# A change to a kernel

A Trainium2 kernel in raw Bass. Each change is traced through the code before it is run; then its result is given, and at the end why.

## The inputs

From the reference program:

~~~python
D_MODEL = 1024
BATCH = 1
SEQ = 256
DEPTH = 2
RET_HEADS = 4
RET_QK_DIM = 128
RET_V_DIM = 256
RET_CHUNK = 128
SB_HEADS = 8
SB_HEAD_DIM = 128
SB_BLOCK = 128
D_FF = 4 * D_MODEL
ROPE_BASE = 10000.0
NORM_EPS = 1e-6
GN_EPS = 1e-5
RET_QK = RET_HEADS * RET_QK_DIM
RET_V = RET_HEADS * RET_V_DIM
SB_W = SB_HEADS * SB_HEAD_DIM
IN_SIZES = (RET_QK, RET_QK, RET_V, RET_V, SB_W, SB_W, SB_W, D_MODEL, D_MODEL)
D_IN = RET_QK * 2 + RET_V * 2 + SB_W * 3 + D_MODEL * 2
DEPTH_2 = 1
D_MIX = D_MODEL
POOL_WINDOWS = (2, 4, 8, 16)
POOL_GROUPS = len(POOL_WINDOWS)
POOL_CH = 64
POOL_WIDTH = POOL_GROUPS * POOL_CH
MAX_WIN = max(POOL_WINDOWS)
HGRN_WIDTH = D_MIX - POOL_WIDTH
HGRN_HEAD_DIM = 128
HGRN_HEADS = HGRN_WIDTH // HGRN_HEAD_DIM
CHUNK = 64
D_FF_2 = 4 * D_MODEL
RMS_EPS = 1e-5
IN_WIDTH = POOL_WIDTH + 4 * HGRN_WIDTH
_drawn_inputs = setup_inputs
def setup_inputs(seed=0):
    out = dict(first_inputs(seed))
    for name, value in second_inputs(seed + 1).items():
        if name != "x":
            out[name + "_2"] = value
    return out
def setup_inputs(seed=0):
    import zlib
    import numpy as np
    out = dict(_drawn_inputs(seed))
    spreads = {}
    factors = {'hgrn_norm_g_2': 2.67}
    for name, (base, spread) in spreads.items():
        noise = np.random.default_rng([zlib.crc32(name.encode()), seed]).standard_normal(out[name].shape)
        drawn = base * np.exp(spread * noise) if base else spread * noise
        out[name] = __import__('jax').numpy.asarray(drawn.astype(out[name].dtype))
    for name, factor in factors.items():
        out[name] = (out[name] * factor).astype(out[name].dtype)
    return out
~~~

## The kernel

This version passes the check below. Parts that the changes do not touch are left out, as marked.

~~~python
import math
from contextlib import ExitStack
import numpy as np
import concourse.bass as bass
from concourse import mybir
F32 = mybir.dt.float32
F32R = mybir.dt.float32r
U32 = mybir.dt.uint32
# ... lines 9 to 14 stand in the diff
TILES = T // P
KT = D // P
DEPTH = 2
HALF = 512
RET_H, SB_H, HG_H = 4, 8, 6
CAUSAL = T + P
# ... lines 21 to 38 left out
class Place:
    def __init__(self, fixed, *terms):
        self.fixed = fixed + sum(reg * stride for reg, stride in terms if isinstance(reg, int))
        self.terms = tuple(t for t in terms if not isinstance(t[0], int))
    def __add__(self, n):
        return Place(self.fixed + n, *self.terms)
    def slot(self, n):
        assert all(stride % n == 0 for _, stride in self.terms)
        return self.fixed % n
    def count(self, more=0, per=1):
        v = self.fixed // per + more
        for reg, stride in self.terms:
            v = reg * (stride // per) + v
        return v
def constants():
# ... lines 54 to 60 left out
    decay = np.zeros((P, RET_H, CAUSAL), f)
    for h in range(RET_H):
# ... lines 63 to 66 left out
    before = (s < t).astype(f)
# ... lines 68 to 80 left out
def build(nc, x, w_in, p_ret, p_sb, w_out, w_up, w_down, g_mix, g_mlp, g_final, norm_mix_g_2, w_in_2, pool_w_2,
# ... lines 82 to 84 left out
    with ctx:
# ... lines 86 to 89 left out
        def place(name, shape, dtype, offset=None):
            size = int(np.prod(shape[1:])) * mybir.dt.size(dtype)
            if offset is None:
                offset = at[0]
                at[0] += -(-size // 32) * 32
            assert offset + size <= SLAB, (name, offset + size - SLAB)
            return nc.alloc_sbuf_tensor_at(name, shape, dtype, offset=base + offset)
# ... lines 97 to 102 left out
        xs = place("xs", [P, TILES, D], F32)
        hT = place("hT", [P, KT, 2 * T], F32R)
        gain = place("gain", [P, 2, D], F32)
        htok_at = at[0]
        htok = place("htok", [P, TILES, D], F32)
# ... lines 108 to 111 left out
        row_sumsq = place("row_sumsq", [P, 2], F32)
        row_scale = place("row_scale", [P, 2], F32)
        row_bias = place("row_bias", [P, 2], F32)
        meansq = place("meansq", [P, 2], F32)
        rstd = place("rstd", [P, 2], F32)
        powers = place("powers", [P, 2], F32)
# ... lines 118 to 123 stand in the diff
        later, ones = sq_r[:, 2, :], sq_r[:, 3, :]
        rope_c = place("rope_c", [P, 2, T], F32)
        levels_c = place("levels_c", [P, MASKED, CHUNK], F32)
        hcol = place("hcol", [P, 8, HG_H], F32)
        pool_w = place("pool_w", [P, 2, P], F32)
        mix_c_at = at[0]
        decay_c = place("decay_c", [P, RET_H, CAUSAL], F32)
# ... lines 131 to 135 left out
        sbv = place("sbv", [P, TILES, D], F32)
        ret_at = at[0]
        retqkv = place("retqkv", [P, RET_H, 4, T], F32)
        retT = place("retT", [P, RET_H * 2, 2 * T], F32R, ret_at)
        u_at = at[0]
        gr = place("gr", [P, KT, T], F32)
        squares_at = at[0]
        gates = place("gates", [P, 2, KT, T], F32)
        zs = place("zs", [P, 2, CAUSAL], F32, htok_at)
        soft = place("soft", [P, 2, CAUSAL], F32, htok_at + 2 * CAUSAL * 4)
        logw = place("logw", [P, 2, CAUSAL], F32)
        wts = place("wts", [P, 2, CAUSAL], F32)
        rs = place("rs", [P, CAUSAL], F32)
        y_at = at[0]
        ry = place("ry", [P, 2, 2, T], F32)
        rest_hi = place("rest_hi", [P, 2, CAUSAL], F32R, at[0])
        rest_lo = place("rest_lo", [P, 2, CAUSAL], F32R, htok_at)
# ... lines 153 to 159 stand in the diff
        us = place("us", [P, 2, T], F32, y_at)
        junk = place("junk", [P, 2, HALF], F32, y_at)
        usq = place("usq", [P, 2, T], F32, y_at + 2 * T * 4)
        wide = place("wide", [P, TILES, D], F32, squares_at)
        wide_sq = place("wide_sq", [P, TILES, D], F32, squares_at + TILES * D * 4)
        counts_c = place("counts_c", [P, 2, T], F32, htok_at)
# ... lines 166 to 183 left out
        hv = place("hv", [P, TILES, HG_H * P], F32)
        st = place("st", [P, HG_H * TILES, P], F32)
# ... lines 186 to 190 left out
        ps = ctx.enter_context(nc.psum_tensor("ps", [P, 8, HALF], F32))
        def sem(name):
            return ctx.enter_context(nc.semaphore(name))
        raw_in = [sem(f"raw_in{i}") for i in range(SLOTS)]
        hi_ready = sem("hi_ready")
        lo_ready = sem("lo_ready")
        piece_used = sem("piece_used")
        pair_act = sem("pair_act")
        pair_free = sem("pair_free")
        consts_in, masks_in = sem("consts_in"), sem("masks_in")
        x_in = [sem("x_in0"), sem("x_in1")]
        ident_in = sem("ident_in")
        gain_in = [sem("gain_in0"), sem("gain_in1")]
        small_set = sem("small_set")
        x_ready, row_gained = sem("x_ready"), sem("row_gained")
        sq_ready = sem("sq_ready")
        wide_ready, wide_sq_ready, wide_step = (sem(n) for n in ("wide_ready", "wide_sq_ready", "wide_step"))
        mean_ready = sem("mean_ready")
        rstd_ready = sem("rstd_ready")
        h_ready = sem("h_ready")
        h_hi, h_lo, row_sq, row_mean, row_ready = (sem(n) for n in ("h_hi", "h_lo", "row_sq", "row_mean", "row_ready"))
        h_turned = sem("h_turned")
        out_full = sem("out_full")
        down_full = sem("down_full")
        z_full, z_masked, z_abs, sb_exp, softplus, log_beta, neg_log_rest = (
            sem(n) for n in ("z_full", "z_masked", "z_abs", "sb_exp", "softplus", "log_beta", "neg_log_rest"))
        after_full, log_weight, weight_exp, sb_out, sb_hi, sb_lo = (
            sem(n) for n in ("after_full", "log_weight", "weight_exp", "sb_out", "sb_hi", "sb_lo"))
# ... lines 219 to 227 stand in the diff
            sem(n) for n in ("gate_clamped", "gate_exp", "gate_soft", "gate_max", "gate_sig", "gate_done"))
        branch_a, branch_b, merged, merged_hi, merged_lo = (
            sem(n) for n in ("branch_a", "branch_b", "merged", "merged_hi", "merged_lo"))
        u_squared, u_hi, u_lo = (sem(n) for n in ("u_squared", "u_hi", "u_lo"))
        consts2_in, cols_in, pads_zero, pool_w_zero, pool_w_in = (
            sem(n) for n in ("consts2_in", "cols_in", "pads_zero", "pool_w_zero", "pool_w_in"))
        lb_step, pool_step, pool_full, pool_hi = (
            sem(n) for n in ("lb_step", "pool_step", "pool_full", "pool_hi"))
        f_clamped, f_exp, f_soft, f_sig, f_k, f_done, span_done = (
            sem(n) for n in ("f_clamped", "f_exp", "f_soft", "f_sig", "f_k", "f_done", "span_done"))
        silu_clamped, silu_exp, silu_soft, silu_sig, silu_done, g_scaled = (
            sem(n) for n in ("silu_clamped", "silu_exp", "silu_soft", "silu_sig", "silu_done", "g_scaled"))
        q_ready, k_even, k_odd, pairs_full, placed_dve, placed_act = (
            sem(n) for n in ("q_ready", "k_even", "k_odd", "pairs_full", "placed_dve", "placed_act"))
        o_full, o_copied, o_squared, o_mean, o_log, o_rstd, o_normed, o_gated, o_hi, y_lo = (
            sem(n) for n in ("o_full", "o_copied", "o_squared", "o_mean", "o_log", "o_rstd", "o_normed", "o_gated",
                             "o_hi", "y_lo"))
        out_sent = sem("out_sent")
        block = ctx.enter_context(nc.Block())
        MIXER = [(name, i) for name, n in (("sbv", 4), ("sbq", 4), ("sbk", 4), ("rq", 2), ("rk", 2),
# ... lines 248 to 254 left out
        def mixer_use(k):
            return sum(1 for name, i in MIXER[:k] if name not in ("sbv", "rv") or i % 2)
# ... lines 257 to 261 left out
        GATES = {"rg": 0, "ga": 4, "gb": 8}
        def stages(k):
            todo = []
            for name, at_piece in (("sb_after", 9), ("sb_out", 11), ("sb_rest", 8), ("sb_logs", 7), ("sb_scores", 6)):
                for p in range(SB_H // 2):
                    if k == at_piece + 3 * p:
# ... lines 268 to 274 stand in the diff
            return todo
        def mixer2_piece(k):
            for name, n in (("f", 3), ("q", 3), ("pool", 1), ("v", 3), ("g", 3), ("wout", 4)):
                if k < n:
                    return name, k
                k -= n
# ... lines 281 to 289 left out
        def other(n, odd):
            m = LEVELS[n]
            b = spans[n][:, :, :].rearrange("p h (b two) -> p (h b) two", two=2)[:, :, odd:odd + 1]
            return b.to_broadcast([P, HG_H * T // (2 * m), m])
# ... lines 294 to 296 left out
        def _(sp):
            def piece_in(piece, source):
                sp.wait_ge(piece_used, piece.count(1))
                s = piece.slot(SLOTS)
                d = raw[:, s, :].rearrange("p (k c) -> p k c", k=source.shape[1])
                sp.dma_start(d, source).then_inc(raw_in[s], 16)
            def gain_load(n, source, read=None):
                sp.wait_ge(*(read or (h_ready, n.count(1) * 4)))
                sp.dma_start(gain[:, n.slot(2), :], source.partition_broadcast(P)).then_inc(gain_in[n.slot(2)], 16)
            def across(w, column):
                return w.rearrange("(k p) c -> p k c", p=P)[:, :, column:column + 256]
            def along(w, row, column):
                return w.rearrange("(k p) c -> p k c", p=P)[:, row:row + 4, column:column + HALF]
# ... lines 310 to 330 left out
            for L in range(DEPTH):
                for k in range(MIX_PIECES):
                    kind, i = mixer_piece(k)
                    piece = Place(k, (L, LAYER_PIECES))
                    column = {"rq": 0, "rk": 512, "rv": 1024, "rg": 2048, "sbq": 3072, "sbk": 4096, "sbv": 5120,
                              "ga": 6144, "gb": 7168}.get(kind)
                    if kind in ("sbv", "rv"):
                        source = along(w_in[L], 4 * (i % 2), column + HALF * (i // 2))
# ... lines 339 to 390 left out
            sp.wait_ge(out_sent, 16 * 2 * TILES)
        @block.tensor
        def _(pe):
            def mm(o, lhsT, rhs, start, stop):
                return pe.matmul(o, lhsT, rhs, start=start, stop=stop)
# ... lines 396 to 399 left out
            def across(piece, use, moving, between=None):
                hi, lo = split_ready(piece)
                pe.wait_ge(pair_free, use.count(1))
                for m in range(2):
                    bank = ps[:, 2 * use.slot(2) + m, :]
# ... lines 405 to 422 left out
            def hi_products(piece, use, t):
                pe.wait_ge(hi_ready, piece.count(1) * 2)
                if t == 0:
                    pe.wait_ge(pair_free, use.count(1))
                tokens = slice(t * P, (t + 1) * P)
                for m in range(2):
                    bank = ps[:, 2 * use.slot(2) + m, :].rearrange("p (s t) -> p s t", s=2)
# ... lines 430 to 433 left out
            def lo_products(piece, use):
                pe.wait_ge(lo_ready, piece.count(1))
                for m in range(2):
                    bank = ps[:, 2 * use.slot(2) + m, T:2 * T]
# ... lines 438 to 488 left out
            def out_products(piece, i, t, moving):
                hi, lo = split_ready(piece)
                for k in range(4):
                    w = slice(k * HALF, (k + 1) * HALF)
# ... lines 493 to 495 left out
            def out_piece(piece, i, moving=hT):
                for t in range(TILES):
# ... lines 498 to 506 left out
            def causal(bank, lhs0, lhs1, rhs):
                mm(bank[:, 0:T], lhs0, rhs, True, True)
                return mm(bank[:, T:CAUSAL], lhs1, rhs[:, P:T], True, True)
            pe.wait_ge(ident_in, 16)
            for L in range(DEPTH):
# ... lines 512 to 514 left out
                def stage(name, i):
                    pair, head = Place(i, (L, SB_H // 2)), Place(i, (L, RET_H))
                    if name == "sb_scores":
                        pe.wait_ge(pair_free, use_of("sbk", i, L).count(3))
# ... lines 519 to 522 left out
                    elif name == "sb_after":
# ... lines 524 to 527 left out
                        for j in range(2):
                            bank = ps[:, 6 + j, :]
                            hi, lo = rest_hi[:, j, :], rest_lo[:, j, :]
                            mm(bank[:, 0:T], later, hi[:, 0:T], True, False)
                            mm(bank[:, 0:T], later, lo[:, 0:T], False, False)
                            mm(bank[:, P:T], ones, hi[:, T:CAUSAL], False, False)
                            mm(bank[:, P:T], ones, lo[:, T:CAUSAL], False, True)
                            mm(bank[:, T:CAUSAL], later, hi[:, T:CAUSAL], True, False)
                            last = mm(bank[:, T:CAUSAL], later, lo[:, T:CAUSAL], False, True)
                        last.then_inc(after_full, 1)
                    elif name == "sb_out":
                        pe.wait_ge(weight_exp, pair.count(1))
                        pe.wait_ge(pair_free, use_of("sbv", 2 * (i // 2), L).count(3))
                        for j in range(2):
                            o = ps[:, 6, j * T:(j + 1) * T]
                            c = (2 * i + j) * P
                            mm(o, sbv[:, 0, c:c + P], wts[:, j, 0:T], True, False)
                            last = mm(o[:, P:T], sbv[:, 1, c:c + P], wts[:, j, T:CAUSAL], False, True)
                        last.then_inc(sb_out, 1)
                    elif name == "ret_scores":
                        pe.wait_ge(rope_done, Place(1, (L, 2)).count(1))
                        if i:
                            pe.wait_ge(ret_decayed, head.count(0))
                        k = retqkv[:, i, 1, :]
# ... lines 552 to 570 stand in the diff
                    piece = Place(k, (L, LAYER_PIECES))
                    use = Place(mixer_use(k), (L, LAYER_USES))
                    if kind in ("sbv", "rv"):
                        def products(j, t, half):
                            hi, lo = split_ready(piece + j)
                            row = i % 2 + j
                            for kk in (2 * half, 2 * half + 1):
                                w = slice(kk * HALF, (kk + 1) * HALF)
                                last = three(ps[:, 2 * use.slot(2) + t, :], hT[:, 4 * row + kk, :], t, hi[:, w], lo[:, w],
                                             row == 0 and kk == 0, row == 1 and kk == 3)
                            return last
                        if i % 2 == 0:
                            pe.wait_ge(pair_free, use.count(1))
# ... lines 584 to 599 left out
                        elif k > 1:
                            for t in range(TILES):
# ... lines 602 to 612 left out
                    else:
                        if kind == "pret":
                            pe.wait_ge(ret_lo, Place(RET_H - 1, (L, RET_H)).count(1))
# ... lines 616 to 629 left out
            def joined(piece, use, between):
                hi, lo = split_ready(piece)
                pe.wait_ge(pair_free, use.count(1))
# ... lines 633 to 674 left out
            def slot(n):
                for kind, i in PAIR_SLOTS.get(n, ()):
                    if kind == "out":
                        pe.wait_ge(placed_act, CROSS - MASKED + 1)
                        for r in range(DIAGS):
                            for j in range(2):
                                h = 2 * r + j
                                o, c = ps[:, 4 + r, j * T:(j + 1) * T], slice(h * P, (h + 1) * P)
                                mm(o[:, 0:P], hv[:, 0, c], st[:, 2 * h, :], True, True)
                                mm(o[:, P:T], hv[:, 0, c], cross[:, h, :], True, False)
                                last = mm(o[:, P:T], hv[:, 1, c], st[:, 2 * h + 1, :], False, True)
                            last.then_inc(o_full, 1)
                    elif kind == "mean":
                        pe.wait_ge(pool_step, 9)
                        pe.wait_ge(pool_w_in, 16 * len(WINDOWS))
                        for b in range(2):
                            last = mm(ps[:, 7, b * T:(b + 1) * T], pool_w[:, b, :], pmix[:, b, :], True, True)
                        last.then_inc(pool_full, 1)
                        for r in range(DIAGS):
                            pe.wait_ge(o_copied, r + 1)
                            pe.wait_ge(o_squared, r + 1)
                            mm(ps[:, 4 + r, :], mean_w, o_square[:, 2 * r:2 * r + 2, :], True, True).then_inc(o_mean, 1)
                    else:
                        pairs(kind, i)
            for k in range(MIX2_PIECES):
                kind, i = mixer2_piece(k)
                piece, use = Place(first + k), Place(use0 + k)
                if kind == "v":
                    hi, lo = split_ready(piece)
                    pe.wait_ge(pair_free, use.count(1))
# ... lines 705 to 724 left out
        def _(act):
            def convert(piece):
                s = piece.slot(SLOTS)
                act.wait_ge(raw_in[s], piece.count(1, SLOTS) * 16)
                for half in HALVES:
                    act.activation(w_hi[:, s, half], raw[:, s, half], ACT.Copy).then_inc(hi_ready, 1)
            def carry_cross(piece, use):
                act.wait_ge(piece_used, piece.count(SLOTS + 1))
                b = 2 * use.slot(2)
                act.activation(carry[:, use.slot(2), :, :], ps[:, b:b + 2, T:2 * T], ACT.Copy).then_inc(pair_act, 1)
# ... lines 735 to 741 left out
            def turned_hi(h, t, c):
                act.wait_ge(h_turned, h.count(0) * 4 + (2 * t + c + 1))
                act.activation(hT[:, 4 * c:4 * c + 4, t * P:(t + 1) * P],
                               ps[:, token_bank(t, c), :].rearrange("p (k c) -> p k c", c=P),
                               ACT.Copy).then_inc(h_hi, 1)
# ... lines 747 to 775 left out
            for L in range(DEPTH):
# ... lines 777 to 792 left out
                def stage(name, i):
                    pair, head = Place(i, (L, SB_H // 2)), Place(i, (L, RET_H))
# ... lines 795 to 799 left out
                    elif name == "sb_rest":
                        act.wait_ge(neg_log_rest, pair.count(1))
                        act.activation(rest_hi[:, :, :], zs[:, :, :], ACT.Copy).then_inc(rest_rounded, 1)
# ... lines 803 to 805 left out
                    elif name == "sb_out":
                        act.wait_ge(sb_out, pair.count(1))
                        act.activation(sbT[:, 2 * i:2 * i + 2, 0:T],
                                       ps[:, 6, :].rearrange("p (j t) -> p j t", j=2), ACT.Copy).then_inc(sb_hi, 1)
                    elif name == "rotate":
                        act.wait_ge(pair_free, use_of("rk", 1, L).count(3))
                        act.wait_ge(rest_split, Place(3, (L, SB_H // 2)).count(1))
                        if i:
                            act.wait_ge(rope_done, Place(0, (L, 2)).count(1))
                        swapped = ry[:, :, :, :].rearrange("p a e t -> p (a e) t")
                        act.activation(swapped[0:P // 2], retqkv[P // 2:P, :, i, :], ACT.Copy)
# ... lines 817 to 829 stand in the diff
                        act.wait_ge(ret_log, head.count(1))
                        act.activation(rrstd[:, :], rrstd[:, :], ACT.Exp, scale=-0.5).then_inc(ret_rstd, 1)
                for k in range(MIX_PIECES):
                    kind, i = mixer_piece(k)
                    piece = Place(k, (L, LAYER_PIECES))
                    use = Place(mixer_use(k), (L, LAYER_USES))
                    if kind in ("sbv", "rv"):
                        if i % 2 == 1:
                            act.wait_ge(piece_used, piece.count(SLOTS + 1))
                            b = ps[:, 2 * use.slot(2), :]
                            if kind == "sbv":
# ... lines 841 to 848 stand in the diff
                        convert(piece + AHEAD)
                    gate = Place(GATES.get(kind, 0) + i, (L, 12))
                    if kind in ("rg", "ga", "gb"):
                        act.wait_ge(gate_clamped, gate.count(1))
                        act.activation(gtmp[:, :, :], gtmp[:, :, :], ACT.Exp, scale=-1.0).then_inc(gate_exp, 1)
                        act.wait_ge(gate_exp, gate.count(1))
# ... lines 855 to 866 left out
            def wide_square(t, c):
                q = slice(c * HALF, (c + 1) * HALF)
                act.wait_ge(wide_ready, 2 * t + c + 1)
                act.activation(wide_sq[:, t, q], wide[:, t, q], ACT.Square, scale=D ** -0.5,
# ... lines 871 to 883 left out
            for t in range(TILES):
                act.wait_ge(rstd_ready, 2 * 2 + (t + 1))
                act.activation(xs[:, t, :], wide[:, t, :], ACT.Copy, scale=rstd[:, t:t + 1]).then_inc(x_ready, 2)
            def taken(piece, use, o, width=T):
                act.wait_ge(piece_used, piece.count(SLOTS + 1))
                b = 2 * use.slot(2)
                act.activation(o, ps[:, b:b + 2, 0:width], ACT.Copy).then_inc(pair_act, 1)
# ... lines 891 to 910 left out
            def gate_scale(i):
                act.wait_ge(silu_done, DIAGS + i + 1)
                for h in (2 * i, 2 * i + 1):
                    act.activation(hg[:, h, :], hg[:, h, :], ACT.Copy, scale=hcol[:, HNORM, h:h + 1]).then_inc(g_scaled, 1)
            def carry_keys(n):
# ... lines 916 to 923 left out
                if n == CROSS - 1:
                    act.activation(k_cross[:, :, m:P], k_level(n)[:, :, m:P], ACT.Copy).then_inc(k_odd, 1)
                else:
                    act.activation(blocks(k_level(n + 1), m, 1), blocks(k_level(n), m, 1), ACT.Copy).then_inc(k_odd, 1)
            def put(n):
                act.wait_ge(pairs_full, DIAGS + n + 1)
                o = ps[:, pair_bank(n):pair_bank(n) + 2, :].rearrange("p b c -> p (b c)")[:, 0:HG_H * P]
                if n == CROSS:
                    act.activation(cross[:, :, :], o.rearrange("p (h c) -> p h c", c=P), ACT.Copy).then_inc(placed_act, 1)
# ... lines 933 to 941 left out
            for k in range(MIX2_PIECES):
# ... lines 943 to 953 left out
                if k == 11:
                    for r in range(DIAGS):
                        act.wait_ge(o_full, r + 1)
                        o = ps[:, 4 + r, :].rearrange("p (h t) -> p h t", h=2)
                        act.activation(o_square[:, 2 * r:2 * r + 2, :], o, ACT.Square).then_inc(o_squared, 1)
# ... lines 959 to 1003 left out
                for r in {11: (0,), 12: (1, 2)}.get(k, ()):
                    act.wait_ge(o_gated, r + 1)
                    act.activation(yT[:, 2 + 2 * r:4 + 2 * r, 0:T], ho[:, 2 * r:2 * r + 2, :],
                                   ACT.Copy).then_inc(o_hi, 1)
# ... lines 1008 to 1011 left out
        def _(pool):
            def scales(m, eps, arriving=False):
                for t in range(TILES):
                    c = slice(t, t + 1)
                    if arriving:
                        pool.wait_ge(x_in[t], 16)
                        pool.sem_inc(x_ready, 2)
                    pool.wait_ge(sq_ready, m.count(0) * 4 + 2 * (t + 1))
                    pool.tensor_scalar(meansq[:, c], sumsq[:, 2 * t:2 * t + 1], sumsq[:, 2 * t + 1:2 * t + 2], eps,
                                       ALU.add, ALU.add).then_inc(mean_ready, 1)
                    pool.wait_ge(mean_ready, m.count(0) * 2 + (t + 1))
                    pool.tensor_tensor(rstd[:, c], meansq[:, c], powers[:, 0:1], ALU.pow).then_inc(rstd_ready, 1)
            def mlp(stage, eps):
                for t in range(TILES):
                    c = slice(t, t + 1)
                    pool.wait_ge(row_sq, stage.count(0) * 2 + (t + 1))
                    pool.tensor_tensor(row_sumsq[:, c], row_sumsq[:, c], eps, ALU.add).then_inc(row_mean, 1)
# ... lines 1029 to 1038 left out
            pool.sem_inc(piece_used, SLOTS)
            pool.sem_inc(pair_free, 2)
            pool.sem_inc(h_ready, 8)
            for L in range(DEPTH):
                scales(Place(L), NORM_EPS, arriving=not L)
                for k in range(MIX_PIECES):
                    kind, i = mixer_piece(k)
                    if k == 20 and L == 1:
                        lbs = [hcol[:, r, :] for r in (LB_LOGIT, LB_EXP, LB, ONE_LESS)]
                        pool.wait_ge(cols_in, 64)
                        pool.tensor_tensor(lbs[1], lbs[0], lbs[0], ALU.subtract).then_inc(lb_step, 1)
                        pool.wait_ge(lb_step, 3)
                        pool.tensor_tensor(hcol[:, LB_P, :], lbs[1], hcol[:, LB_INV, :], ALU.mult).then_inc(lb_step, 1)
                        pool.wait_ge(lb_step, 4)
                        pool.tensor_tensor(lbs[2], hcol[:, LB_P, :], hcol[:, LB_P, :], ALU.subtract).then_inc(lb_step, 1)
                        pool.wait_ge(lb_step, 5)
                        pool.tensor_scalar(lbs[3], lbs[2], -1.0, 1.0, ALU.mult, ALU.add).then_inc(lb_step, 1)
                    if kind == "rg":
                        pool.wait_ge(gate_sig, Place(GATES[kind] + i, (L, 12)).count(1))
                        g = gr[:, 2 * i:2 * i + 2, :]
                        pool.tensor_tensor(g, g, gtmp[:, :, :], ALU.mult).then_inc(gate_done, 1)
                    for name, i in stages(k):
# ... lines 1061 to 1073 stand in the diff
                            pool.wait_ge(consts_in, 32)
                            v = retqkv[:, :, i, :]
                            pool.tensor_tensor(v, v, rope_c[:, 0:1, :].to_broadcast([P, RET_H, T]),
                                               ALU.mult).then_inc(rope_cos, 1)
                mlp(Place(0, (L, 1)), norm_eps[:, 0:1])
            first = DEPTH * LAYER_PIECES
            for t in range(TILES):
                c = slice(t, t + 1)
                pool.wait_ge(sq_ready, 8 + 2 * (t + 1))
                pool.tensor_scalar(meansq[:, c], sumsq[:, 2 * t:2 * t + 1], sumsq[:, 2 * t + 1:2 * t + 2], NORM_EPS,
                                   ALU.add, ALU.add).then_inc(mean_ready, 1)
                pool.wait_ge(mean_ready, 4 + (t + 1))
                pool.tensor_scalar(row_bias[:, c], meansq[:, c], RMS_EPS, None, ALU.mult).then_inc(wide_step, 1)
                pool.wait_ge(wide_sq_ready, 2 * (t + 1))
                pool.wait_ge(wide_step, 3 * t + 1)
                pool.tensor_scalar(wide_scale[:, c], wide_sums[:, 2 * t:2 * t + 1], wide_sums[:, 2 * t + 1:2 * t + 2],
                                   row_bias[:, c], ALU.add, ALU.add).then_inc(wide_step, 1)
# ... lines 1091 to 1097 left out
        def _(dve):
            def convert(piece):
                s = piece.slot(SLOTS)
                for n, half in enumerate(HALVES):
                    dve.wait_ge(hi_ready, piece.count(0) * 2 + (n + 1))
                    last = dve.tensor_tensor(w_lo[:, s, half], raw[:, s, half], w_hi[:, s, half].bitcast(F32),
                                             ALU.subtract)
                last.then_inc(lo_ready, 1)
            def split_lo(o, hi, value):
                return dve.tensor_tensor(o, value, hi.bitcast(F32), ALU.subtract)
            def add_cross(use, o):
                dve.wait_ge(pair_act, use.count(1))
                b = 2 * use.slot(2)
                dve.tensor_tensor(o, ps[:, b:b + 2, 0:T], carry[:, use.slot(2), :, :], ALU.add).then_inc(pair_free, 1)
            def quarter(t, c):
                return slice(c * HALF, (c + 1) * HALF)
            def gained(n, h, m, t, c):
                q = quarter(t, c)
                dve.wait_ge(x_ready, n.count(0) * 4 + (2 * t + c + 1))
                dve.wait_ge(gain_in[h.slot(2)], h.count(1, 2) * 16)
                dve.tensor_tensor(htok[:, t, q], xs[:, t, q], gain[:, h.slot(2), q], ALU.mult).then_inc(row_gained, 1)
            def norm_rows(m, t):
                dve.wait_ge(rstd_ready, m.count(0) * 2 + (t + 1))
                for c in range(2):
                    q = quarter(t, c)
                    dve.wait_ge(row_gained, m.count(0) * 4 + (2 * t + c + 1))
                    dve.tensor_scalar(htok[:, t, q], htok[:, t, q], rstd[:, t:t + 1], None, ALU.mult).then_inc(h_ready, 1)
# ... lines 1125 to 1128 left out
            def down_sum(n, h, stage, piece, t, c):
# ... lines 1130 to 1136 left out
                dve.scalar_tensor_tensor(out=xs[:, t, q], in0=ps[:, 4 + 2 * t + c, :], scalar=row_scale[:, t:t + 1],
                                         in1=xs[:, t, q], op0=ALU.mult, op1=ALU.add).then_inc(x_ready, 1)
            def mlp(n, h, stage, piece, use, more):
                def out_row(t, c):
# ... lines 1141 to 1145 left out
                    dve.tensor_tensor(xs[:, t, q], ps[:, 4 + 2 * t + c, :], xs[:, t, q], ALU.add).then_inc(x_ready, 1)
                    dve.wait_ge(x_ready, n.count(0) * 4 + (2 * t + c + 1))
                    dve.wait_ge(gain_in[n.slot(2)], n.count(1, 2) * 16)
                    dve.tensor_tensor(htok[:, t, q], xs[:, t, q], gain[:, n.slot(2), q], ALU.mult).then_inc(h_ready, 1)
# ... lines 1150 to 1159 left out
                def up(piece, use, i, slot, before=True, ahead=True):
                    if before:
                        dve.wait_ge(u_lo, i.count(0))
                    dve.wait_ge(pair_act, use.count(1))
                    b = 2 * use.slot(2)
                    dve.tensor_tensor(us[:, :, :], ps[:, b:b + 2, 0:T], carry[:, use.slot(2), :, :],
                                      ALU.add).then_inc(pair_free, 1)
                    dve.wait_ge(pair_free, use.count(3))
                    dve.scalar_tensor_tensor(out=usq[:, :, :], in0=us[:, :, :], scalar=0.0, in1=us[:, :, :],
                                             op0=ALU.max, op1=ALU.mult).then_inc(u_squared, 1)
# ... lines 1170 to 1172 left out
                    dve.tensor_copy(uT[:, slot, :, 0:T], usq[:, :, :]).then_inc(u_hi, 1)
                    dve.wait_ge(u_hi, i.count(1))
                    split_lo(uT[:, slot, :, T:2 * T], uT[:, slot, :, 0:T], usq[:, :, :]).then_inc(u_lo, 1)
# ... lines 1176 to 1191 left out
            for L in range(DEPTH):
# ... lines 1193 to 1217 left out
                def stage(name, i):
                    pair, head = Place(i, (L, SB_H // 2)), Place(i, (L, RET_H))
                    if name == "sb_scores":
                        dve.wait_ge(z_full, pair.count(1))
                        dve.scalar_tensor_tensor(out=zs[:, :, :], in0=ps[:, 4:6, 0:CAUSAL], scalar=SB_SCALE,
                                                 in1=mask_c[:, :].unsqueeze(1).to_broadcast([P, 2, CAUSAL]),
                                                 op0=ALU.mult, op1=ALU.add).then_inc(z_masked, 1)
                        dve.wait_ge(z_masked, pair.count(1))
                        dve.scalar_tensor_tensor(out=soft[:, :, :], in0=zs[:, :, :], scalar=-1.0, in1=zs[:, :, :],
                                                 op0=ALU.mult, op1=ALU.min).then_inc(z_abs, 1)
                    elif name == "sb_logs":
# ... lines 1229 to 1231 left out
                        dve.scalar_tensor_tensor(out=logw[:, :, :], in0=zs[:, :, :], scalar=0.0, in1=soft[:, :, :],
                                                 op0=ALU.min, op1=ALU.subtract).then_inc(log_beta, 1)
                        dve.wait_ge(log_beta, pair.count(1))
                        dve.scalar_tensor_tensor(out=zs[:, :, :], in0=zs[:, :, :], scalar=0.0, in1=soft[:, :, :],
                                                 op0=ALU.max, op1=ALU.add).then_inc(neg_log_rest, 1)
# ... lines 1237 to 1239 left out
                    elif name == "sb_after":
                        dve.wait_ge(after_full, pair.count(1))
                        dve.tensor_tensor(logw[:, :, :], logw[:, :, :], ps[:, 6:8, 0:CAUSAL],
                                          ALU.subtract).then_inc(log_weight, 1)
# ... lines 1244 to 1247 left out
                    elif name == "rotate":
                        part = Place(i, (L, 2))
                        dve.wait_ge(turned, part.count(1))
                        dve.wait_ge(consts_in, 32)
                        v, tmp = retqkv[:, :, i, :], ry[:, :, :, :].rearrange("p a e t -> p (a e) t")
                        dve.tensor_tensor(tmp, tmp, rope_c[:, 1:2, :].to_broadcast([P, RET_H, T]), ALU.mult).then_inc(rope_sin, 1)
                        dve.wait_ge(rope_cos, part.count(1))
                        dve.wait_ge(rope_sin, part.count(1))
                        dve.tensor_tensor(v, v, tmp, ALU.add).then_inc(rope_done, 1)
# ... lines 1257 to 1274 stand in the diff
                for k in range(MIX_PIECES):
                    kind, i = mixer_piece(k)
                    piece = Place(k, (L, LAYER_PIECES))
                    use = Place(mixer_use(k), (L, LAYER_USES))
# ... lines 1279 to 1290 stand in the diff
                        add_cross(use, sbqk[:, i, 2:4, :])
                    elif kind in ("rq", "rk"):
                        add_cross(use, retqkv[:, 2 * i:2 * i + 2, kind == "rk", :])
                    elif kind == "rg":
                        add_cross(use, gr[:, 2 * i:2 * i + 2, :])
                    elif kind in ("ga", "gb"):
                        add_cross(use, gates[:, kind == "gb", 2 * i:2 * i + 2, :])
                    elif kind in ("psb", "pret"):
# ... lines 1299 to 1307 left out
                        dve.wait_ge(pair_free, use.count(3))
                        if kind == "psb":
                            dve.tensor_tensor(gates[:, 1, rows, :], gates[:, 1, rows, :], gtmp[:, :, :],
                                              ALU.mult).then_inc(branch_b, 1)
                        else:
                            dve.tensor_tensor(gtmp[:, :, :], gates[:, 0, rows, :], gtmp[:, :, :],
                                              ALU.mult).then_inc(branch_a, 1)
                            dve.wait_ge(branch_a, part.count(1))
                            dve.tensor_tensor(gtmp[:, :, :], gates[:, 1, rows, :], gtmp[:, :, :],
                                              ALU.add).then_inc(merged, 1)
# ... lines 1318 to 1322 left out
                    if gate is not None:
                        gate = Place(gate + i, (L, 12))
                        g = gr[:, 2 * i:2 * i + 2, :] if kind == "rg" else gates[:, kind == "gb", 2 * i:2 * i + 2, :]
                        dve.wait_ge(pair_free, use.count(3))
                        if gate.fixed:
                            dve.wait_ge(gate_sig, gate.count(0))
                        if kind == "rg" and i or kind == "ga" and i == 0:
                            dve.wait_ge(gate_done, Place(i if kind == "rg" else RET_H, (L, RET_H)).count(0))
# ... lines 1331 to 1333 left out
                    if gate is not None:
                        dve.wait_ge(gate_soft, gate.count(1))
                        dve.scalar_tensor_tensor(out=gtmp[:, :, :], in0=g, scalar=-1.0, in1=gtmp[:, :, :],
                                                 op0=ALU.mult, op1=ALU.max).then_inc(gate_max, 1)
# ... lines 1338 to 1349 left out
            def wide_sum(t, c):
# ... lines 1351 to 1353 left out
                dve.tensor_tensor(wide[:, t, q], xs[:, t, q], gain[:, 0, q], ALU.mult).then_inc(wide_ready, 1)
            def wide_gained(t, c):
# ... lines 1356 to 1358 left out
                dve.tensor_tensor(htok[:, t, q], wide[:, t, q], gain[:, 1, q], ALU.mult).then_inc(row_gained, 1)
            def wide_rows(t):
                dve.wait_ge(wide_step, 3 * (t + 1))
                for c in range(2):
                    q = quarter(t, c)
                    dve.wait_ge(row_gained, 8 + (2 * t + c + 1))
                    dve.tensor_scalar(htok[:, t, q], htok[:, t, q], wide_scale[:, t:t + 1], None,
                                      ALU.mult).then_inc(h_ready, 1)
# ... lines 1367 to 1382 left out
            def forget_in(i, use):
                z = hz[:, 2 * i:2 * i + 2, :]
                if i < 2:
                    add_cross(use, z)
                    dve.wait_ge(pair_free, use.count(3))
                else:
                    dve.wait_ge(pair_act, use.count(1))
                    dve.sem_inc(pair_free, 1)
                dve.tensor_scalar(z, z, GATE_FLOOR, None, ALU.max).then_inc(f_clamped, 1)
            def keys(i):
# ... lines 1393 to 1395 left out
                for h in (2 * i, 2 * i + 1):
                    dve.scalar_tensor_tensor(out=hk[:, h, :], in0=he[:, h, :], scalar=hcol[:, ONE_LESS, h:h + 1],
                                             in1=hz[:, h, :], op0=ALU.mult, op1=ALU.mult).then_inc(f_k, 1)
            def span(n):
# ... lines 1400 to 1404 left out
                dve.tensor_tensor(spans[n][:, :, :].rearrange("p h b -> p (h b)"), two[:, :, 0], two[:, :, 1],
                                  ALU.mult).then_inc(span_done, 1)
            def next_keys(n):
# ... lines 1408 to 1417 left out
                if n == CROSS - 1:
                    dve.tensor_tensor(k_cross[:, :, 0:m], k_level(n)[:, :, 0:m],
                                      spans[n][:, :, 1:2].to_broadcast([P, HG_H, m]), ALU.mult).then_inc(k_even, 1)
                else:
                    dve.tensor_tensor(blocks(k_level(n + 1), m, 0), blocks(k_level(n), m, 0), other(n, 1),
                                      ALU.mult).then_inc(k_even, 1)
            def silu_in(n, v, use):
                dve.wait_ge(pair_act, use.count(1))
                dve.sem_inc(pair_free, 1)
# ... lines 1427 to 1429 left out
            def silu_out(n, v):
                dve.wait_ge(silu_sig, n + 1)
                dve.tensor_tensor(v, v, htmp[:, :, :], ALU.mult).then_inc(silu_done, 1)
            def first_query(i):
# ... lines 1434 to 1436 left out
                dve.tensor_tensor(qp[:, h2, :], hq[:, h2, :], hz[:, h2, :], ALU.mult).then_inc(q_ready, 1)
            def next_query(n):
# ... lines 1439 to 1443 left out
                if n == CROSS - 1:
                    dve.tensor_tensor(qp[:, :, P + m:T], qp[:, :, P + m:T], spans[n][:, :, 2:3].to_broadcast([P, HG_H, m]),
                                      ALU.mult).then_inc(q_ready, 1)
                else:
                    q = blocks(qp[:, :, :], m, 1)
                    dve.tensor_tensor(q, q, other(n, 0), ALU.mult).then_inc(q_ready, 1)
            def put_diagonal(r):
                dve.wait_ge(pairs_full, r + 1)
                dve.tensor_tensor(st[:, 4 * r:4 * r + 4, :], ps[:, 4 + r, :].rearrange("p (j c) -> p j c", c=P),
                                  ident.unsqueeze(1).to_broadcast([P, 4, P]), ALU.mult).then_inc(placed_dve, 1)
# ... lines 1454 to 1465 left out
            def window(j):
# ... lines 1467 to 1473 left out
                dve.tensor_tensor(pads[:, j + 1, b, PAD:], pads[:, j, b, PAD:], pads[:, j, b, PAD - w:PAD + T - w],
                                  ALU.add).then_inc(pool_step, 1)
            def pool_means():
                dve.wait_ge(pool_step, 4)
                for g in range(len(WINDOWS)):
                    rows = slice(64 * (g % 2), 64 * (g % 2) + 64)
                    dve.tensor_tensor(pmix[rows, g // 2, :], pads[rows, g + 1, g // 2, PAD:],
                                      counts_c[rows, g // 2, :], ALU.mult).then_inc(pool_step, 1)
                dve.wait_ge(pool_step, 8)
                dve.tensor_tensor(pmix[:, :, :], pmix[:, :, :], pads[:, 0, :, PAD:],
                                  ALU.subtract).then_inc(pool_step, 1)
            def normed(r):
# ... lines 1486 to 1488 left out
                dve.tensor_tensor(v, v, o_scale[:, 2 * r:2 * r + 2, :], ALU.mult).then_inc(o_normed, 1)
# ... lines 1490 to 1608 left out
~~~

## The check

Each version is built for the chip and then run in the instruction-level simulator with its race detector on. The run must end, and the outputs must be finite and agree with the reference within bounds. A version can fail by a data race, a semaphore race, a deadlock, NaN or inf, wrong values, a read of memory that it has not written, or a refusal by the build. The simulator fills memory that was never written with NaN and refuses most reads of bytes that still belong to an earlier tile.

## Change 1, to the kernel above

~~~diff
--- before.py
+++ after.py
@@ -9,6 +9,7 @@
 U8 = mybir.dt.uint8
 ALU = mybir.AluOpType
 ACT = mybir.ActivationFunctionType
+X_AXIS = mybir.AxisListType.X
 P = 128
 D = 1024
 T = 256
@@ -118,6 +119,7 @@
         rms_eps = place("rms_eps", [P, 1], F32)
         norm_eps = place("norm_eps", [P, 2], F32)
         gn_eps = place("gn_eps", [P, 1], F32)
+        v_sums = place("v_sums", [P, 2 * TILES], F32)
         sq_r = place("sq_r", [P, 4, P], F32R, at[0])
         sq_c = place("sq_c", [P, 4, P], F32)
         ident, mean_w = (sq_c[:, i, :] for i in (0, 1))
@@ -153,7 +155,6 @@
         rsq = place("rsq", [P, 2, T], F32)
         rrstd = place("rrstd", [P, T], F32)
         gtmp = place("gtmp", [P, 2, T], F32)
-        rsum = place("rsum", [P, T], F32, htok_at)
         squares_at += 2 * 2 * T * 4
         squares = place("squares", [P, D], F32, squares_at)
         uT = place("uT", [P, 3, 2, 2 * T], F32R, u_at)
@@ -219,9 +220,8 @@
         ret_summed, square_rounded = sem("ret_summed"), sem("square_rounded")
         rest_rounded, rest_split = sem("rest_rounded"), sem("rest_split")
         turned, rope_cos, rope_sin, rope_done = (sem(n) for n in ("turned", "rope_cos", "rope_sin", "rope_done"))
-        ret_scores, ret_decayed, ret_out, ret_copied, ret_mean, ret_centred, ret_squared, ret_var = (
-            sem(n) for n in ("ret_scores", "ret_decayed", "ret_out", "ret_copied", "ret_mean", "ret_centred",
-                             "ret_squared", "ret_var"))
+        v_summed, ret_scores, ret_decayed, ret_out, ret_squared, ret_var = (
+            sem(n) for n in ("v_summed", "ret_scores", "ret_decayed", "ret_out", "ret_squared", "ret_var"))
         ret_log, ret_rstd, ret_normed, ret_gated, ret_hi, ret_lo = (
             sem(n) for n in ("ret_log", "ret_rstd", "ret_normed", "ret_gated", "ret_hi", "ret_lo"))
         gate_clamped, gate_exp, gate_soft, gate_max, gate_sig, gate_done = (
@@ -268,7 +268,7 @@
                         todo.append((name, p))
             if k in (18, 19):
                 todo.append(("rotate", k - 18))
-            for name, at_piece in (("ret_var", 27), ("ret_mean", 25), ("ret_out", 23), ("ret_scores", 21)):
+            for name, at_piece in (("ret_var", 25), ("ret_out", 23), ("ret_scores", 21)):
                 for h in range(RET_H):
                     if k == at_piece + 2 * h:
                         todo.append((name, h))
@@ -552,19 +552,18 @@
                         causal(ps[:, 4, :], k[:, 0:P], k[:, P:T], retqkv[:, i, 0, :]).then_inc(ret_scores, 1)
                     elif name == "ret_out":
                         pe.wait_ge(ret_decayed, head.count(1))
+                        pe.wait_ge(ret_gated, head.count(0))
+                        pe.wait_ge(ret_squared, head.count(0))
                         pe.wait_ge(pair_free, use_of("rv", 2 * (i // 2), L).count(3))
                         for e in range(2):
                             o = ps[:, 5, e * T:(e + 1) * T]
                             mm(o, retqkv[:, i, 2, e * P:(e + 1) * P], rs[:, 0:T], True, False)
                             last = mm(o[:, P:T], retqkv[:, i, 3, e * P:(e + 1) * P], rs[:, T:CAUSAL], False, True)
                         last.then_inc(ret_out, 1)
-                    elif name == "ret_mean":
+                    elif name == "ret_var":
                         if i == 0:
                             pe.wait_ge(sb_lo, Place(3, (L, 4)).count(1))
-                        pe.wait_ge(ret_summed, head.count(0) * 2 + 1)
-                        mm(ps[:, 6, 0:T], mean_w, rsum[:, :], True, True).then_inc(ret_mean, 1)
-                    elif name == "ret_var":
-                        pe.wait_ge(ret_summed, head.count(1) * 2)
+                        pe.wait_ge(ret_summed, head.count(1))
                         mm(ps[:, 7, 0:T], mean_w, rsq[:, 0, :], True, True).then_inc(ret_var, 1)
                 for k in range(MIX_PIECES):
                     kind, i = mixer_piece(k)
@@ -817,13 +816,8 @@
                         act.activation(swapped[P // 2:P], retqkv[0:P // 2, :, i, :], ACT.Copy).then_inc(turned, 1)
                     elif name == "ret_out":
                         act.wait_ge(ret_out, head.count(1))
-                        if i >= 2:
-                            act.wait_ge(ret_lo, head.count(-1))
-                        act.activation(ry[:, i % 2, :, :], ps[:, 5, :].rearrange("p (e t) -> p e t", e=2),
-                                       ACT.Copy).then_inc(ret_copied, 1)
-                    elif name == "ret_mean":
-                        act.wait_ge(ret_centred, head.count(1))
-                        act.activation(rsq[:, :, :], ry[:, i % 2, :, :], ACT.Square).then_inc(ret_squared, 1)
+                        act.activation(rsq[:, :, :], ps[:, 5, :].rearrange("p (e t) -> p e t", e=2),
+                                       ACT.Square).then_inc(ret_squared, 1)
                     elif name == "ret_var":
                         act.wait_ge(ret_var, head.count(1))
                         act.activation(rrstd[:, :], ps[:, 7, 0:T], ACT.Ln, bias=gn_eps[:, 0:1]).then_inc(ret_log, 1)
@@ -841,8 +835,7 @@
                                 act.activation(sbv[:, 0, HALF * (i // 2):HALF * (i // 2 + 1)], b,
                                                ACT.Copy).then_inc(pair_act, 1)
                             else:
-                                act.activation(retqkv[:, 2 * (i // 2):2 * (i // 2) + 2, 2, :],
-                                               b.rearrange("p (h c) -> p h c", h=2), ACT.Copy).then_inc(pair_act, 1)
+                                act.sem_inc(pair_act, 1)
                     elif kind != "wout":
                         carry_cross(piece, use)
                     if k < MIX_PIECES - 1:
@@ -1061,13 +1054,7 @@
                         pair = Place(i, (L, SB_H // 2))
                         if name == "ret_out":
                             head = Place(i, (L, RET_H))
-                            pool.wait_ge(ret_copied, head.count(1))
-                            if i:
-                                pool.wait_ge(ret_mean, head.count(0))
-                            pool.tensor_tensor(rsum[:, :], ry[:, i % 2, 0, :], ry[:, i % 2, 1, :],
-                                               ALU.add).then_inc(ret_summed, 1)
-                        elif name == "ret_mean":
-                            pool.wait_ge(ret_squared, Place(i, (L, RET_H)).count(1))
+                            pool.wait_ge(ret_squared, head.count(1))
                             pool.tensor_tensor(rsq[:, 0, :], rsq[:, 0, :], rsq[:, 1, :], ALU.add).then_inc(ret_summed, 1)
                         elif name == "rotate":
                             pool.wait_ge(turned, Place(i, (L, 2)).count(1))
@@ -1257,18 +1244,17 @@
                     elif name == "ret_scores":
                         dve.wait_ge(ret_scores, head.count(1))
                         dve.tensor_tensor(rs[:, :], ps[:, 4, 0:CAUSAL], decay_c[:, i, :], ALU.mult).then_inc(ret_decayed, 1)
-                    elif name == "ret_mean":
-                        dve.wait_ge(ret_mean, head.count(1))
-                        y = ry[:, i % 2, :, :]
-                        dve.tensor_tensor(y, y, ps[:, 6:7, 0:T].to_broadcast([P, 2, T]), ALU.subtract).then_inc(ret_centred, 1)
+                    elif name == "ret_out":
+                        dve.wait_ge(ret_out, head.count(1))
+                        dve.wait_ge(gate_done, head.count(1))
+                        dve.tensor_tensor(ry[:, i % 2, :, :], ps[:, 5, :].rearrange("p (e t) -> p e t", e=2),
+                                          gr[:, 2 * i:2 * i + 2, :], ALU.mult).then_inc(ret_gated, 1)
                     elif name == "ret_var":
                         y = ry[:, i % 2, :, :]
                         dve.wait_ge(ret_rstd, head.count(1))
+                        dve.wait_ge(ret_gated, head.count(1))
                         dve.tensor_tensor(y, y, rrstd[:, :].unsqueeze(1).to_broadcast([P, 2, T]), ALU.mult).then_inc(ret_normed, 1)
                         dve.wait_ge(ret_normed, head.count(1))
-                        dve.wait_ge(gate_done, head.count(1))
-                        dve.tensor_tensor(y, y, gr[:, 2 * i:2 * i + 2, :], ALU.mult).then_inc(ret_gated, 1)
-                        dve.wait_ge(ret_gated, head.count(1))
                         dve.tensor_copy(retT[:, 2 * i:2 * i + 2, 0:T], y).then_inc(ret_hi, 1)
                         dve.wait_ge(ret_hi, head.count(1))
                         split_lo(retT[:, 2 * i:2 * i + 2, T:2 * T], retT[:, 2 * i:2 * i + 2, 0:T], y).then_inc(ret_lo, 1)
@@ -1279,12 +1265,21 @@
                     if kind in ("sbv", "rv"):
                         if i % 2 == 1:
                             dve.wait_ge(pair_act, use.count(1))
-                            b = ps[:, 2 * use.slot(2) + 1, :]
+                            bank = 2 * use.slot(2)
                             if kind == "sbv":
-                                dve.tensor_copy(sbv[:, 1, HALF * (i // 2):HALF * (i // 2 + 1)], b).then_inc(pair_free, 1)
+                                dve.tensor_copy(sbv[:, 1, HALF * (i // 2):HALF * (i // 2 + 1)],
+                                                ps[:, bank + 1, :]).then_inc(pair_free, 1)
                             else:
-                                dve.tensor_copy(retqkv[:, 2 * (i // 2):2 * (i // 2) + 2, 3, :],
-                                                b.rearrange("p (h c) -> p h c", h=2)).then_inc(pair_free, 1)
+                                b = ps[:, bank:bank + 2, :].rearrange("p t (h c) -> p t h c", h=2)
+                                sums = v_sums[:, :].rearrange("p (t h) -> p t h", t=TILES)
+                                dve.tensor_reduce(sums, b, X_AXIS, ALU.add).then_inc(v_summed, 1)
+                                dve.wait_ge(v_summed, Place(i // 2, (L, 2)).count(1))
+                                for t in range(TILES):
+                                    last = dve.scalar_tensor_tensor(
+                                        out=retqkv[:, 2 * (i // 2):2 * (i // 2) + 2, 2 + t, :],
+                                        in0=sums[:, t, :].unsqueeze(2).to_broadcast([P, 2, T]), scalar=-1.0 / T,
+                                        in1=b[:, t], op0=ALU.mult, op1=ALU.add)
+                                last.then_inc(pair_free, 1)
                     elif kind == "sbq":
                         add_cross(use, sbqk[:, i, 0:2, :])
                     elif kind == "sbk":
~~~

### Trace

1. Hunks in order.
- `X_AXIS` is added.
- `v_sums`, [P, 4] F32, is added (16 bytes, a 32-byte slot).
- `rsum`, an alias at `htok_at`, goes.
- Semaphores: `ret_copied`, `ret_mean` and `ret_centred` go, and `v_summed` comes.
- Schedule: `ret_mean` goes, and `ret_var` moves from 27+2h to 25+2h.
- PE: `ret_out` gains waits on `ret_gated` and `ret_squared`. The mean matmul into bank 6 goes, and the `sb_lo` guard moves to `ret_var`, bank 7.
- ACT: `ret_out` squares bank 5 straight into `rsq`. The rv copy becomes `sem_inc(pair_act, 1)`.
- Pool: the `rsum` add goes, and the `rsq` add moves to `ret_out`.
- DVE: `ret_out` multiplies bank 5 by `gr` into `ry`, `ret_var` scales by `rrstd`, and the rv piece reduces and centres V.

2. Is the algebra the same? The output is the sum over s of rs[s,t]·v[s,c], and its mean over the 256 values of c equals the same sum with v's row mean. Subtracting the row mean from v therefore centres the output. `scalar=-1.0 / T` has T = 256, which equals RET_V_DIM. A bank of 512 splits as h=2, c=256, one head each. The variance comes from the ungated squares, and (y·g)·rstd equals (y·rstd)·g. Values hold up to rounding.

3. Shapes in the rv piece. `b` is [P,2,2,256], and `sums` is [P,2,2] over 4 columns. For t=0, `in0` is [P,2,1] broadcast to [P,2,256], `in1` is `b[:, 0]`, and the output is `retqkv[:, 0:2, 2, :]`; for t=1 the output is slot 3. For i=3 the heads are 2:4. Only one tensor input lies in PSUM, so the VectorE rule of one PSUM tensor input holds. The output is F32 in SBUF. The argument order of `tensor_reduce` cannot be settled from the printed lines.

4. Read after write on `v_sums`. The reduce increments `v_summed`, and the wait is `Place(i // 2, (L, 2)).count(1)`: 1 and 2 in layer 0, 3 and 4 in layer 1. There is one reduce per odd i, so the counts match. The next reduce rewrites `v_sums` after the reads: at k=18, between the two reduces, DVE waits for its own `rope_sin`.

5. Does `act.sem_inc(pair_act, 1)` overtake an earlier increment? The Trainium skill's PSUM page says a sequencer instruction does not wait for dispatched engine work. Stage numbers place rv at pieces 16 to 19. At k=17 the earlier `pair_act` increment is the carry of piece 15. A possible fault is the new increment meeting DVE's wait for piece 15. Between them ACT runs the sb_scores stage of k=15, whose body is left out. At k=14, `sb_rest` precedes the carry and does not help. `piece_used` for piece 17 does not prove that carry finished.

6. Step 5 continued. The semaphores `z_abs`, `sb_exp` and `softplus` exist, and the printed gate code shows the matching pattern: Exp, then `act.wait_ge(gate_exp, ...)` on ACT itself. Such a self-wait after the carry would prove the carry finished, since ACT is strict FIFO. The stage's deciding lines are left out, so this remains a small residue. At k=19 the previous increment is itself a `sem_inc`, already ordered. The carry of piece 20 comes later in the queue.

7. Release of the rv banks. DVE reads both banks in the reduce and in the two final operations. `last.then_inc(pair_free, 1)` sits on t=1, after t=0 in the same FIFO. PE `ret_out` waits `pair_free` for `use_of("rv", 2 * (i // 2), L).count(3)`, which is the initial 2 plus use+1, so slots 2 and 3 are both written. The increment per use is still one.

8. Bank 5. PE writes head i after `ret_gated` ≥ i+4L and `ret_squared` ≥ i+4L, so both readers of head i-1 are finished. For head 0 of layer 0 both are 0. The earlier sb score readers of bank 5 come before pair 3's weights and `sb_after`, which PE issued at k=18, before k=23. That closes.

9. Do ACT and DVE meet in bank 5? ACT waits `ret_out` and squares; DVE waits `ret_out` and `gate_done` and multiplies. Nothing printed orders the two reads. The PSUM page says reads against reads collide on silicon. The check, however, is a simulator with a race detector. The second mixer has a similar shape: ACT squares `ps[:, 4 + r, :]` after `o_full` alone, and PE waits both `o_copied` and `o_squared` before rewriting that bank. If the copy were chained behind the square, one of those waits would be redundant. The copy's own lines are left out. Two reads of unchanged bytes cannot alter values; only a bank-conflict rule covering reads would reject them. This remains the main risk.

10. `rsq` and `rrstd`. `rest_hi` is placed at `at[0]` without advancing it, so `rsq` (2048 bytes) and `rrstd` (1024 bytes) alias its 3072 bytes. The first write of `rsq` is now at k=23. PE's reads of `rest_hi` at k=18 precede the `ret_out` matmuls, and PE matmuls complete in order, so waiting for `ret_out` covers them. For head 1, ACT at k=25 first waits `ret_var` of head 0, so PE has read `rsq` and Pool's add has finished. `rrstd` of head 0 is rewritten by the Ln of head 1 at k=27. That Ln follows the Square of head 1, which follows PE's `ret_out` 1, and that waits for `ret_gated` only up to 1.

11. Step 10, the `rrstd` reader. DVE reads `rrstd` for head 0 in `ret_var` at k=25, before its `ret_out` for head 1. PE `ret_out` 2 at k=27 needs `ret_gated` 2, but the Ln of head 1 needs `ret_var` 1 from PE at k=27. PE reached that point after `ret_scores` 2 at k=25, and that waits `ret_decayed` ≥ 2, from DVE at k=23. Only piece traffic remains: PE's pieces 26 and 27 need `pair_free` from pieces 24 and 25, and DVE frees piece 25 before its k=25 stages. The visible gate chain closes it: at k=26 ACT waits `gate_clamped` for ga 2, which DVE issues after its k=25 stages, where `ret_var` 0 and the self-wait on `ret_normed` stand. ACT reaches the Ln of k=27 later still.

12. Bank 7. PE `ret_var` 0 waits `sb_lo` for pair 3. For head 1 it waits `ret_summed` 2, which needs the Square of head 1, queued on ACT behind the Ln of head 0. Closed. `ret_summed` now has one increment per head, matching `head.count(1)`.

13. `ry`. DVE writes head 0 at k=23, after the rotation reads on DVE itself. Head 2 at k=27 follows `ret_var` 0 at k=25: at k=26 DVE waits for the `pair_free` increment of its own `add_cross`. Its only former foreign writer, ACT's copy, is gone. `ret_var` waits `ret_gated`, then `ret_normed`, then `ret_hi`. `retT` head i covers exactly 4 KiB, the bytes of `retqkv` head i, and is written after `ret_out` i has read them.

14. Circular waits. Head 0: scores at 21, out at 23 (PE, then ACT, DVE and Pool), variance at 25. Head 3: 27, 29 and 31, before pret reads. Each wait points to an earlier stage or an earlier engine in the same stage. `gate_done` for head i comes from k=20+i, ahead of k=23+2i on Pool.

15. Weighing. Arithmetic, counts, aliases and stage order close. Open are the unordered pair of reads in bank 5, and to a lesser degree the bare `sem_inc` on `pair_act`. The riskiest new access is DVE's read of bank 5 beside ACT's; its later overwrite is closed by `pe.wait_ge(ret_gated, head.count(0))` with `pe.wait_ge(ret_squared, head.count(0))`. The forecast is a pass, with a bank conflict as the next most likely result.

Verdict before the run: it passes the check (chance of passing: 74 in 100).

### Result

The version failed with a data race.

~~~text
PsumBankConflict: PSUM bank conflict (core 0): Activation READ(ps) and the earlier DVE READ(ps) both use PSUM bank 5, partitions 0-31, and nothing orders them: the earlier instruction is DVE instruction #133 and engine Activation is only synchronized with DVE instructions through #132.
Prior Instruction I-7821 : DVE TensorTensor wait:S[gate_done]>=1 out=[dt.float32@ry_90_set:[[1024, 128], [1, 512]]] in=[dt.float32@ps_set+2560:[[4096, 128], [1, 512]], dt.float32@gr_83_set:[[2048, 128], [1, 512]]] op=AluOpType.mult  update:S[ret_gated]++1
Current Instruction I-6376 : ACT Activation wait:S[ret_out]>=1 out=[dt.float32@rsq_93_set:[[512, 128], [1, 512]]] in=[dt.float32@ps_set+2560:[[4096, 128], [1, 512]], 0, 1, 0] func=ActivationFunctionType.Square  update:S[ret_squared]++1
~~~

## Trying a fix

Step 9 found this fault. DVE's multiply by `gr` (I-7821, DVE instruction #133, `update:S[ret_gated]++1`) and ACT's Square (I-6376, `wait:S[ret_out]>=1`) read bank 5; ACT is synchronized with DVE only through #132. ACT must wait for `ret_gated`, a direction that also orders `rrstd` reuse.

~~~diff
--- before.py
+++ after.py
@@ -817,4 +817,5 @@
                     elif name == "ret_out":
                         act.wait_ge(ret_out, head.count(1))
+                        act.wait_ge(ret_gated, head.count(1))
                         act.activation(rsq[:, :, :], ps[:, 5, :].rearrange("p (e t) -> p e t", e=2),
                                        ACT.Square).then_inc(ret_squared, 1)
~~~

The multiply of each head now finishes before its Square starts, and `ret_gated` has one increment per head, so `head.count(1)` fits. DVE's multiply needs only `ret_out` and an earlier `gate_done`, nothing from that Square, so no circle shows in the printed lines. The next increment follows PE's wait for `ret_squared`. The left-out order of stages and gates, and the bare `sem_inc` on `pair_act`, remain small risks; a pass is likely. Chance of passing: 86 in 100.

The patched version passed the check.

The pass confirms that ordering the two reads of bank 5 is enough; the patched version was not run on a chip. It cures the fault. "ACT must wait for `ret_gated`" is too strong: a wait in the other direction would also order the reads. The wait gives up the overlap of Square and multiply and holds each Square behind `gate_done`. The printed lines support the `rrstd` ordering alone.

## Why change 1 failed

The deciding rule is on the Trainium skill's PSUM page: two engines on one bank and quadrant collide, reads against reads included. That page measured ScalarE-read with VectorE-read raising the error, with mostly wrong data for colliding readers. A chip would be harmed whenever the reads overlap. Before the change only ACT read bank 5 after `ret_out`, copying it into `ry`; DVE worked from `ry`.

The trace in hindsight. Step 9 went wrong. It found the unordered pair and then wrote "Two reads of unchanged bytes cannot alter values; only a bank-conflict rule covering reads would reject them." The PSUM page says colliding readers mostly get wrong data, and the result shows that the check counts such a pair of reads as a data race. The printed waits of the two readers were enough to forecast a bank conflict.

The step also leaned on the second mixer: `o_copied` and `o_squared` both awaited by PE was taken to hint at unordered reads. A redundant wait proves nothing about whether the copy follows the square. Step 15 then ranked the missing order, which step 9 had found, below a pass.

Step 13 is false in calling the removed copy the only foreign writer of `ry`: ACT's rotation writes `swapped`, a view of `ry`; DVE's wait on `turned` orders it. The `sem_inc` on `pair_act` doubted in steps 5 and 6 stands unchanged in the patched version, which passed; that settles nothing for a chip.

To carry over. When a change lets ACT and DVE both read the same quadrants of a PSUM bank after one matmul increment, look for a wait, direct or through a chain of other waits, that makes one reader start after the other's completion. A shared producer wait, or a later PE wait on both, does not order them.
